# A change to a kernel

A Trainium2 kernel in Tile for eight cores. Each change is traced through the code before it is run; then its result is given, and at the end why.

## The inputs

From the reference program:

~~~python
D_MODEL = 1024
BATCH = 1
SEQ = 256
DEPTH = 2
DEC_BATCH = 1
DEC_SEQ = 256
PAST_LEN = 128
BRANCH_WIDTH = 512
N_BRANCHES = 5
DIFF_HEADS = 4
DIFF_HEAD_DIM = 64
DIFF_V_DIM = 128
PARTIAL_ROPE_DIM = DIFF_HEAD_DIM // 4
ROPE_THETA = 500000.0
SC_KERNEL = 3
CONF_KERNEL = 31
MLA_HEADS = 4
MLA_NOPE = 64
MLA_ROPE = 32
MLA_V = 128
MLA_Q_RANK = 256
MLA_KV_RANK = 128
MLA_ROPE_THETA = 10000.0
MEM_HEADS = 4
MEM_HEAD_DIM = 128
N_MEM = 256
Q_BLOCK = 128
EPS = 1e-6
IN_SPLITS = (
    DIFF_HEADS * 2 * DIFF_HEAD_DIM, DIFF_HEADS * 2 * DIFF_HEAD_DIM, DIFF_HEADS * DIFF_V_DIM, BRANCH_WIDTH,
    BRANCH_WIDTH, BRANCH_WIDTH, BRANCH_WIDTH, BRANCH_WIDTH,
    2 * BRANCH_WIDTH, BRANCH_WIDTH,
    MLA_Q_RANK, MLA_KV_RANK, MLA_ROPE, BRANCH_WIDTH,
    MEM_HEADS * MEM_HEAD_DIM, BRANCH_WIDTH,
    N_BRANCHES * D_MODEL,
)
IN_COLS = sum(IN_SPLITS)
kernel_name = "hybrid_parallel_gated_encoder"
_drawn_inputs = setup_float32
def setup_float32(seed: int = 0) -> dict:
    key = jax.random.key(0)
    ks = jax.random.split(key, 32)
    f32 = jnp.float32
    n = lambda k, shape, s=1.0: (jax.random.normal(k, shape, f32) * s)
    gain = lambda k, shape: 1.0 + 0.02 * jax.random.normal(k, shape, f32)
    return {
        "x_prompt": n(ks[0], (BATCH, SEQ, D_MODEL)),
        "x_sample": n(ks[1], (DEC_BATCH, DEC_SEQ, D_MODEL)),
        "mem_prompt": n(ks[2], (BATCH, N_MEM, D_MODEL)),
        "mem_sample": n(ks[3], (DEC_BATCH, N_MEM, D_MODEL)),
        "norm_pre": gain(ks[4], (DEPTH, D_MODEL)),
        "w_in": n(ks[5], (DEPTH, D_MODEL, IN_COLS), D_MODEL ** -0.5),
        "diff_lambda": n(ks[6], (DEPTH, 4, DIFF_HEAD_DIM), 0.1),
        "diff_subln": gain(ks[7], (DEPTH, DIFF_V_DIM)),
        "sconv_w": n(ks[8], (DEPTH, SC_KERNEL, BRANCH_WIDTH), SC_KERNEL ** -0.5),
        "conf_dw_w": n(ks[9], (DEPTH, CONF_KERNEL, BRANCH_WIDTH), CONF_KERNEL ** -0.5),
        "conf_dw_b": n(ks[10], (DEPTH, BRANCH_WIDTH), 0.02),
        "conf_ln_g": gain(ks[11], (DEPTH, BRANCH_WIDTH)),
        "conf_ln_b": n(ks[12], (DEPTH, BRANCH_WIDTH), 0.02),
        "mla_q_norm": gain(ks[13], (DEPTH, MLA_Q_RANK)),
        "mla_w_uq": n(ks[14], (DEPTH, MLA_Q_RANK, MLA_HEADS * (MLA_NOPE + MLA_ROPE)), MLA_Q_RANK ** -0.5),
        "mla_kv_norm": gain(ks[15], (DEPTH, MLA_KV_RANK)),
        "mla_w_ukv": n(ks[16], (DEPTH, MLA_KV_RANK, MLA_HEADS * (MLA_NOPE + MLA_V)), MLA_KV_RANK ** -0.5),
        "mem_norm": gain(ks[17], (DEPTH, D_MODEL)),
        "mem_w_kv": n(ks[18], (DEPTH, D_MODEL, 2 * MEM_HEADS * MEM_HEAD_DIM), D_MODEL ** -0.5),
        "w_branch": n(ks[19], (DEPTH, N_BRANCHES, BRANCH_WIDTH, D_MODEL), BRANCH_WIDTH ** -0.5),
        "w_out": n(ks[20], (DEPTH, D_MODEL, D_MODEL), D_MODEL ** -0.5),
        "norm_post": gain(ks[21], (DEPTH, D_MODEL)),
    }
def setup_float32(seed=0):
    import zlib
    import numpy as np
    out = dict(_drawn_inputs(seed))
    spreads = {}
    factors = {'diff_subln': 11.534,
     'conf_dw_b': 2.847,
     'conf_ln_g': 14.619,
     'conf_ln_b': 30.85,
     'mla_q_norm': 8.0,
     'mla_kv_norm': 8.0,
     'mem_norm': 8.0}
    for name, (base, spread) in spreads.items():
        noise = np.random.default_rng([zlib.crc32(name.encode()), seed]).standard_normal(out[name].shape)
        drawn = base * np.exp(spread * noise) if base else spread * noise
        out[name] = __import__('jax').numpy.asarray(drawn.astype(out[name].dtype))
    for name, factor in factors.items():
        out[name] = (out[name] * factor).astype(out[name].dtype)
    return out
def setup_inputs():
    return {k: jnp.asarray(v).astype(jnp.bfloat16) for k, v in setup_float32(0).items()}
~~~

## The kernel

This version passes the check below. Parts that the changes do not touch are left out, as marked.

~~~python
import math
from contextlib import ExitStack
import numpy as np
import concourse.bass as bass
from concourse import mybir
from concourse.kernels.custom_comms.operand import DstId, remote_transfer
from concourse.kernels.custom_comms.subchip_allgather import plan
from concourse.libnrt import PhysicalAddress, get_dma_mask_from_physical, logical_to_physical_core_id
BF = mybir.dt.bfloat16
HF = mybir.dt.float16
F32 = mybir.dt.float32
AF = mybir.ActivationFunctionType
ALU = mybir.AluOpType
AX = mybir.AxisListType
P = 128
T = 256
D = 1024
# ... lines 18 to 23 left out
def _rope_consts():
# ... lines 25 to 45 left out
    gsum = (np.arange(P)[:, None] % 32 == np.arange(P)[None, :] % 32).astype(np.float32) / D
# ... lines 47 to 50 left out
        kernel = _Kernel(tc, ins, outs, es)
        with tc.manual_schedule():
            kernel.run()
class _Kernel:
    DOUBLE = ("ga", "gb", "bc", "bx")
    def __init__(self, tc, ins, outs, es):
# ... lines 57 to 61 left out
        self.cst = es.enter_context(tc.sbuf_pool(name="cst", bufs=1))
        self.w1 = es.enter_context(tc.sbuf_pool(name="w1", bufs=1))
        self.wk = es.enter_context(tc.sbuf_pool(name="wk", bufs=2))
# ... lines 65 to 71 left out
        self.S = [dict(), dict()]
        self.flight = []
    def load_x(self, pre):
        x = self.cst.tile([P, 2, 2, T], BF, name=f"own_{pre}")
        for t in range(2):
            for j, n in enumerate(("prompt", "sample")):
                src = self.ins[f"{pre}_{n}"][0].rearrange("(t r i) c -> t r i c", t=2, r=4)[t][bass.ds(self.q, 1)]
                self.nc.sync.dma_start(out=x[:, j, t, :], in_=src.rearrange("o i (g c) -> (o g) i c", g=4))
        return x
    def mine(self, x):
        return x[:, bass.ds(self.st, 1), :, :].rearrange("p a t c -> p (a t) c")
    def load_gain(self):
        self.rows = self.cst.tile([64, 2, P], BF, name="rows")
# ... lines 85 to 93 left out
    def small_loads(self):
        ins, cst = self.ins, self.cst
        qs = bass.ds(self.q * P, P)
        one = lambda ap: ap.rearrange("l (o c) -> o l c", o=1)
        self.rowz = cst.tile([4, 2, P], BF, name="rowz")
        self.gp = cst.tile([P, 2, T], BF, name="gp")
        self.dl = cst.tile([P, 2, 4 * 64], BF, name="dl")
# ... lines 101 to 109 left out
    def hold(self, ap):
        n = self.nheld = getattr(self, "nheld", -1) + 1
        if n == 0:
            self.token = self.cst.tile([1, 128], BF, name="token")
        self.nc.sync.dma_start(out=self.token[0:1, n:n + 1], in_=ap if ap.dtype == BF else ap.bitcast(BF))
    def prep_gain(self, li):
        nc = self.nc
        ps = self.pt.tile([P, 8, P], BF, name="tr")
        nc.tensor.transpose(ps[:, 0, 0:8], self.rows[0:8, li, :], self.identb[0:8, 0:8])
        g = self.cst.tile([P, 8], F32, name=f"gn{li}")
        nc.vector.tensor_copy(g[:], ps[:, 0, 0:8])
        self.S[li]["gn"] = g
# ... lines 122 to 125 left out
    def paced(self, t, src):
# ... lines 127 to 130 left out
        next(self.smalls, None)
    def load_win(self, li, *names):
        cols = dict(ga=C_A, gb=C_B, bc=B_C, bx=B_X, aq=A_Q, ak=A_K, av=A_V, bb=B_B, bz=B_Z, eq=E_Q, cz=C_Z, az=A_Z, dz=D_Z, ez=E_Z)
        for n in names:
            self.wload(li, n, self.ins["w_in"][li], [P, 8, P], bass.ds(self.q * P + cols[n], P))
    def load_latent(self, li):
        self.wload(li, "cq", self.ins["w_in"][li], [P, 8, 416], slice(D_CQ, D_CQ + 416))
    def load_heads(self, li):
# ... lines 139 to 143 left out
    def load_late(self, li):
        for i in range(5):
            self.wload(li, f"g{i}", self.ins["w_in"][li], [P, 8, T], bass.ds(self.q * T + GATES + i * D, T))
        for i in range(5):
            self.wload(li, f"b{i}", self.ins["w_branch"][li][i], [P, 4, T], bass.ds(self.q * T, T))
        t = self.w1.tile([P, 2, D], BF, name="wo")
        self.W[li]["o"] = t
        self.paced(t, self.ins["w_out"][li][bass.ds(self.q * T, T), :].rearrange("(m p) c -> p m c", p=P))
    def rsqrt(self, out, ss, scale):
        nc, (n, m) = self.nc, out.shape
        v = self.sm.tile([P, m], F32, name=f"rv{m}")
        if scale == 1.0:
            nc.vector.tensor_scalar(out=v[0:n], in0=ss, scalar1=EPS, scalar2=None, op0=ALU.add)
        else:
            nc.vector.tensor_scalar(out=v[0:n], in0=ss, scalar1=scale, scalar2=EPS, op0=ALU.mult, op1=ALU.add)
        nc.gpsimd.tensor_tensor(out=out, in0=v[0:n], in1=self.mhalf[0:n, 0:m], op=ALU.pow)
    def row_ss(self, xs, scale):
        nc, n = self.nc, len(xs)
# ... lines 162 to 167 stand in the diff
        nc, n = self.nc, ss.shape[1]
        st = self.pt.tile([P, 512], F32, name="st", tag="tr")
        nc.tensor.matmul(st[:, 0:n], lhsT=self.gsum[:], rhs=ss[:], start=True, stop=True)
        r = self.sm.tile([P, n], F32, name=f"rowr{n}", bufs=3)
        self.rsqrt(r[:], st[:, 0:n], 1.0)
# ... lines 173 to 182 stand in the diff
        for dst, gain in pairs:
            nc.vector.tensor_tensor(out=dst.rearrange("p (g j) i -> p j g i", j=2),
                                    in0=ps[:, 0:2, :].rearrange("p j (g i) -> p j g i", g=4),
                                    in1=gain.rearrange("p (g j) -> p j g", j=2).unsqueeze(3).to_broadcast([P, 2, 4, 32]), op=ALU.mult)
    def prep_first(self, li):
        nc, cst, sl = self.nc, self.cst, self.S[li]
        ps = self.pt.tile([P, 8, P], BF, name="tr")
        nc.tensor.transpose(ps[:, 0, 0:45], self.rows[0:45, li, :], self.identb[0:45, 0:45])
        cv = cst.tile([P, 45], F32, name=f"cv{li}")
        nc.vector.tensor_copy(cv[:], ps[:, 0, 0:45])
        cvd = cst.tile([P, 34], BF, name=f"cvd{li}")
        nc.vector.tensor_scalar_mul(cvd[:, 0:31], cv[:, 8:39], 0.5)
        nc.vector.tensor_copy(cvd[:, 31:34], cv[:, 39:42])
        cvf = cst.tile([P, 34], F32, name=f"cvf{li}")
        nc.vector.tensor_copy(cvf[:], cvd[:])
        sl.update(gl=cv[:, 42:45], dg=cst.tile([P, 34, P], BF, name="dg", bufs=1), cvd=cvd, cvf=cvf)
    def prep_small(self, li):
        nc, cst, sl = self.nc, self.cst, self.S[li]
# ... lines 201 to 203 left out
        dv = cst.tile([P, 4], F32, name=f"dv{li}")
# ... lines 205 to 207 left out
        gph = cst.tile([P, T], BF, name=f"gph{li}")
        nc.vector.tensor_scalar_mul(gph[:], self.gp[:, li, :], 0.5)
        sl.update(dv=dv, gph=gph)
    def diag_act(self, li, a, b):
        sl = self.S[li]
        for j in range(a, b):
            self.nc.scalar.activation(out=sl["dg"][:, j, :], in_=self.identb, func=AF.Copy, scale=sl["cvf"][:, j:j + 1])
    def diag(self, li, a, b, eng=None):
        sl = self.S[li]
        (eng or self.nc.gpsimd).tensor_tensor(out=sl["dg"][:, a:b, :], in0=self.identb.unsqueeze(1).to_broadcast([P, b - a, P]),
                                              in1=sl["cvd"][:, a:b].unsqueeze(2).to_broadcast([P, b - a, P]), op=ALU.mult)
    def prep_lam(self, li):
        nc, sm, sl = self.nc, self.sm, self.S[li]
# ... lines 221 to 224 left out
        for a in range(2):
            nc.vector.scalar_tensor_tensor(out=j[:], in0=dl[:, 2 * a], scalar=1.0, in1=dl[:, 2 * a + 1],
                                           op0=ALU.mult, op1=ALU.mult, accum_out=acc[:, a:a + 1])
        ex = sm.tile([P, 2], F32, name="dle")
        nc.scalar.activation(out=ex[:], in_=acc[:], func=AF.Exp)
        lam = self.cst.tile([P, 1], F32, name=f"lam{li}")
# ... lines 231 to 236 left out
    def projT(self, w, rhs):
        ps = self.pp.tile([P, 512], F32, name="pj")
        o = ps[:, 0:T]
        self.proj(w, rhs, o)
        return o
    def tokmajor(self, lhs, rhs_of_k, nk, name):
# ... lines 243 to 247 left out
        v = self.wk.tile([P, 2, P], HF, name=name, bufs=1)
# ... lines 249 to 255 left out
    def rope_dve(self, raw, rp, n, cos, sin):
        nc = self.nc
        o = self.wk.tile([P, 2, T], HF, name="qk", bufs=1)
        t1 = self.wk.tile([P, 2, T], HF, name="qkt", bufs=1)
        bc = lambda tab: tab[0:n].unsqueeze(1).to_broadcast([n, 2, T])
        nc.vector.tensor_tensor(out=o[0:n], in0=raw[0:n], in1=bc(cos), op=ALU.mult)
        nc.vector.tensor_tensor(out=t1[0:n], in0=rp[0:n], in1=bc(sin), op=ALU.mult)
        nc.vector.tensor_tensor(out=o[0:n], in0=o[0:n], in1=t1[0:n], op=ALU.add)
# ... lines 264 to 268 left out
    def normed(self, p, r):
        pn = self.wk.tile([P, 2, T], HF, name="pn")
        for t in range(2):
            self.nc.vector.tensor_scalar(out=pn[:, t, :], in0=p[:, t, :], scalar1=r[:, t:t + 1], scalar2=None, op0=ALU.mult)
        return pn
    def scores(self, qT, kT, scale):
        nc = self.nc
        sp = self.pa.tile([P, 2, T], F32, name="at")
        for t in range(2):
            nc.tensor.matmul(sp[:, t, :], lhsT=qT[:, t * P:(t + 1) * P], rhs=kT, start=True, stop=True)
        m = self.sm.tile([P, 2], F32, name="m")
        nc.vector.reduce_max(m[:], sp[:], axis=AX.X)
        nm = self.sm.tile([P, 2], F32, name="nm")
        nc.vector.tensor_scalar_mul(nm[:], m[:], -scale)
        p = self.wk.tile([P, 2, T], HF, name="p", bufs=3)
        ssum = self.sm.tile([P, 2], F32, name="ssum", bufs=4)
        for t in range(2):
            nc.scalar.activation(out=p[:, t, :], in_=sp[:, t, :], func=AF.Exp, bias=nm[:, t:t + 1], scale=scale,
                                 accum_out=ssum[:, t:t + 1])
        return p, ssum
    def transp(self, a):
        nc = self.nc
        ps = self.pt.tile([P, 8, P], HF, name="tr")
        for t in range(2):
            for kt in range(2):
                nc.tensor.transpose(ps[:, kt * 2 + t, :], a[:, t, kt * P:(kt + 1) * P], self.ident)
        o = self.wk.tile([P, 2, T], HF, name="aT")
        nc.scalar.copy(out=o[:].rearrange("p a b -> p (a b)"), in_=ps[:, 0:4, :].rearrange("p a b -> p (a b)"))
        return o
    def silu2(self, li, name, hT):
        return self.silu2_tail(name, self.projT(self.W[li][name], hT))
    def silu2_tail(self, name, ps):
        nc = self.nc
        th = self.wk.tile([P, T], BF, name="th")
        nc.scalar.activation(out=th[:], in_=ps, func=AF.Tanh, scale=0.5)
        o = self.wk.tile([P, T], BF, name=f"s2{name}", bufs=1)
        nc.vector.scalar_tensor_tensor(out=o[:], in0=th[:], scalar=1.0, in1=ps, op0=ALU.add, op1=ALU.mult)
        return o
# ... lines 307 to 312 left out
    def settle(self):
        if self.unread:
            self.cc.wait_inc(self.done, 16 * len(self.unread), acquire_for_writing=self.unread, block_collective=True)
        self.unread = []
    def send4(self, cc, slot, dst, src, sem):
        done = self.sent(src)
        for arm in self.tc.SwitchCoreId([mybir.EngineType.Pool], n=128):
            me = plan(4, arm.node_id_4 & 1)[arm.pa.phys]
            cc.remote_dma_fused([remote_transfer(dst_ids=self.to(w.dst), dma_engine_mask=w.engines, remote_sem=sem.sem,
                                                 src=src, dst=slot(me.rank)) for w in me.writes], local_sem=done)
        cc.wait_inc(sem, 16, acquire=[dst], expected_ns=2200)
    def scatter4(self, cc, dst, src, sem):
        for arm in self.tc.SwitchCoreId([mybir.EngineType.Pool], n=128):
            pl = plan(4, arm.node_id_4 & 1)
            me = pl[arm.pa.phys]
            transfers = []
            for w in me.writes:
                rd = pl[w.dst].rank
                engines = [e for e in range(16) if w.engines >> e & 1]
                for g in range(4):
                    transfers.append(remote_transfer(
                        dst_ids=self.to(w.dst), dma_engine_mask=1 << engines[g], remote_sem=sem.sem,
                        src=src[32 * rd:32 * rd + 32, g * T:(g + 1) * T], dst=dst[32 * g:32 * g + 32, me.rank, :]))
            cc.remote_dma_fused(transfers)
        cc.wait_inc(sem, 16, acquire=[dst], expected_ns=2200)
    def send_rank0(self, cc, dst, src, sem):
        for arm in self.tc.SwitchCoreId([mybir.EngineType.Pool], n=128):
            r8 = arm.logical % 8
            p0 = logical_to_physical_core_id(arm.logical - r8, arm.node_id_4 & 1, trn_type="TRN2")
            mask = get_dma_mask_from_physical(arm.pa.phys, p0)
            engines = [e for e in range(16) if mask >> e & 1][:8]
            st, r = r8 // 4, r8 % 4
            cc.remote_dma_fused([remote_transfer(
                dst_ids=self.to(p0), dma_engine_mask=(1 << engines[2 * g]) | (1 << engines[2 * g + 1]), remote_sem=sem.sem,
                src=src[32 * g:32 * g + 32, :], dst=dst[32 * r:32 * r + 32, st, g * T:(g + 1) * T]) for g in range(4)])
            if r8 == 0:
                cc.wait_inc(sem, 64, acquire=[dst], expected_ns=2200)
    def run(self):
        nc, tc, cst, ev = self.nc, self.tc, self.cst, self.ev
        c1, c2 = _rope_consts()
        self.evf = [ev.tile([P, 2, D], BF, name=f"evf{t}") for t in range(2)]
        self.mhalf = cst.tile([P, 8], F32, name="mhalf")
        nc.vector.memset(self.mhalf[:], -0.5)
        warm = cst.tile([P, 1], F32, name="warm")
        nc.scalar.activation(out=warm[:], in_=self.mhalf[:, 0:1], func=AF.Exp)
# ... lines 358 to 370 stand in the diff
        self.cosd, self.sind = table[:, tb:tb + T], table[:, tb + T:tb + 2 * T]
        self.cosm, self.sinm = table[:, tb + 2 * T:tb + 3 * T], table[:, tb + 3 * T:tb + 4 * T]
        self.load_latent(0)
        self.load_first()
        self.load_win(0, "gb")
        self.mrows = cst.tile([8, 2, P], BF, name="mrows")
        self.nc.sync.dma_start(out=self.mrows[:], in_=self.ins["mem_norm"].rearrange("l (k c) -> k l c", c=P))
        self.ownm = self.load_x("mem")
        idb = cst.tile([P, P], BF, name="identb")
        nc.vector.tensor_copy(idb[:], self.ident)
        self.identb = idb[:]
        self.gsum = cst.tile([P, P], F32, name="gsum")
        nc.vector.tensor_copy(self.gsum[:], idn[:, P:2 * P])
        self.evh = ev.tile([P, 8, 8, 32], HF, name="evh")
        self.evm = [ev.tile([P, 8, 8, 32], HF, name=f"evm{li}") for li in range(2)]
        self.evc = ev.tile([P, 4, 4, 2, 32], HF, name="evlat")
        self.evs = ev.tile([P, 4, 4], F32, name="evs")
        self.evx = [ev.tile([P, 4, T], BF, name=f"ev{n}") for n in "abcde"]
        self.evz = [ev.tile([P, 4, T], BF, name=f"evz{t}") for t in range(2)]
        shared = [e[:] for e in [self.evh, *self.evm, self.evc, self.evs, *self.evx, *self.evz, *self.evf]]
        with tc.collective(replica_groups=GROUP, shared_outs=shared, sems=28) as cc:
            self.cc, self.sem, self.unread = cc, iter(cc.sems), []
            self.done = next(self.sem)
            self.hs = cst.tile([P, 2, 8, 32], HF, name="hs")
            self.prep_gain(0)
# ... lines 396 to 403 stand in the diff
            self.load_win(0, "ga", "bc", "bx", "aq", "ak")
            nc.sync.dma_start(out=table[:], in_=nc.inline_tensor(c2, name="ktable")[:])
            self.load_win(0, "av")
            self.load_heads(0)
            self.load_win(0, "bz", "bb")
            self.load_win(0, "az")
            self.load_mem_w(0)
            self.load_win(0, "dz", "eq", "ez", "cz")
# ... lines 412 to 414 left out
        for t in range(2):
            for s in range(2):
                nc.sync.dma_start(out=self.outs[s][0, t * P:(t + 1) * P, :], in_=self.evf[t][:, s, :])
    def send_rows(self, dst, src):
        cc, sem, done = self.cc, next(self.sem), self.sent(src[:])
        for arm in self.tc.SwitchCoreId([mybir.EngineType.Pool], n=128):
            me = plan(4, arm.node_id_4 & 1)[arm.pa.phys]
            transfers = []
            for w in me.writes:
                engines = [e for e in range(16) if w.engines >> e & 1]
                for t in range(2):
                    transfers.append(remote_transfer(
                        dst_ids=self.to(w.dst), dma_engine_mask=(1 << engines[2 * t]) | (1 << engines[2 * t + 1]), remote_sem=sem.sem,
                        src=src[:, t].rearrange("p k i -> p (k i)"), dst=dst[:, 4 * t + me.rank].rearrange("p k i -> p (k i)")))
            cc.remote_dma_fused(transfers, local_sem=done)
        cc.wait_inc(sem, 16, acquire=[dst[:]], expected_ns=2600)
    def H(self, t=None):
        a, b = (0, 8) if t is None else (4 * t, 4 * t + 4)
        return lambda k: self.evh[:, a:b, k, :]
    def contiguous(self, src, name):
        c = self.wk.tile([P, 8, 2, P], HF, name=name, bufs=1)
# ... lines 436 to 439 left out
    def mem_a(self):
        nc = self.nc
        gm = []
        for li in range(2):
            ps = self.pt.tile([P, 8, P], BF, name="tr")
            nc.tensor.transpose(ps[:, 0, 0:8], self.mrows[:, li, :], self.identb[0:8, 0:8])
            gm.append(self.cst.tile([P, 8], F32, name=f"gm{li}"))
            nc.vector.tensor_copy(gm[li][:], ps[:, 0, 0:8])
        x = self.mine(self.ownm)
        return x, gm, self.row_rms([x[:, t, :] for t in range(2)], 1.0)
# ... lines 450 to 456 stand in the diff
        mc = self.contiguous(self.evm[li], "tokc")
        kep = self.projT(self.W[li]["mk"], lambda k: self.evm[li][:, :, k, :])
        ke = self.wk.tile([P, T], HF, name="ke", bufs=1)
        self.nc.scalar.copy(out=ke[:], in_=kep)
        return mc, ke
    def mem_v(self, li, mc):
# ... lines 463 to 466 left out
    def latent_mm(self, li, ps, t):
        for k in range(8):
            self.nc.tensor.matmul(ps[32 * t:32 * t + 32, 0:416], lhsT=self.hs[:, t, k, :], rhs=self.W[li]["cq"][:, k, :],
                                  start=(k == 0), stop=(k == 7))
    def latent_a(self, li, ps):
        nc, wk, sm, gl = self.nc, self.wk, self.sm, self.S[li]["gl"]
        jk = wk.tile([P, 384], BF, name="jk", tag="junk")
        ss = sm.tile([P, 2], F32, name="ss2")
        nc.scalar.activation(out=jk[0:64, 0:256], in_=ps[0:64, 0:256], func=AF.Square, scale=1.0 / 16, accum_out=ss[0:64, 0:1])
        nc.scalar.activation(out=jk[0:64, 256:384], in_=ps[0:64, 256:384], func=AF.Square, scale=1.0 / math.sqrt(128.0),
                             accum_out=ss[0:64, 1:2])
        r = sm.tile([P, 2], F32, name="r2")
        self.rsqrt(r[0:64], ss[0:64], 1.0)
        c = wk.tile([P, 416], HF, name="cn", bufs=1)
        nc.scalar.copy(out=c[0:64, 384:416], in_=ps[0:64, 384:416])
        nc.vector.tensor_scalar(out=c[0:64, 0:256], in0=ps[0:64, 0:256], scalar1=r[0:64, 0:1], scalar2=None, op0=ALU.mult)
        nc.vector.tensor_scalar(out=c[0:64, 256:384], in0=ps[0:64, 256:384], scalar1=r[0:64, 1:2], scalar2=None, op0=ALU.mult)
        return c
    def latent_b(self, li, c):
        nc, wk, gl = self.nc, self.wk, self.S[li]["gl"]
        tp = self.pt.tile([P, 8, P], HF, name="tr")
# ... lines 488 to 490 left out
        cs = wk.tile([P, 4, 64], HF, name="cs", bufs=1)
        nc.vector.memset(cs[:, 3, :], 0.0)
        nc.vector.tensor_tensor(out=cs[:, 0:3, :], in0=tp[:, 0:3, 0:64], in1=gl.unsqueeze(2).to_broadcast([P, 3, 64]),
                                op=ALU.mult)
        nc.scalar.copy(out=cs[64:96, 3, :], in_=tp[64:96, 3, 0:64])
        view = self.evc[:].rearrange("p r s t i -> p r (s t i)")
        self.send4(self.cc, lambda r: view[:, r, :], self.evc[:], cs[:].rearrange("p s t -> p (s t)"), next(self.sem))
    def lat(self, s, n=P):
        return self.evc[0:n, :, s, :, :].rearrange("p r t i -> p t r i")
    def out_rows(self, li, t, yb):
        nc, w = self.nc, self.W[li]
        zb = self.wk.tile([P, D], BF, name="zb", bufs=1)
        for h in range(2):
            zp = self.pp.tile([P, 512], F32, name="pj")
            for m in range(2):
                nc.tensor.matmul(zp[:], lhsT=yb[:, m * P:(m + 1) * P], rhs=w["o"][:, m, h * 512:(h + 1) * 512],
                                 start=(m == 0), stop=(m == 1))
            (nc.scalar.copy if h == 0 else nc.vector.tensor_copy)(out=zb[:, h * 512:(h + 1) * 512], in_=zp[:])
        return zb
    def post_a1(self, li, t):
# ... lines 511 to 536 stand in the diff
    def layer(self, li):
        nc, tc, wk, sm, cc = self.nc, self.tc, self.wk, self.sm, self.cc
        w, sl = self.W[li], self.S[li]
        evs, evx = self.evs, self.evx
        H = self.H()
        v32 = lambda ap: ap.rearrange("p (t r i) -> p t r i", t=2, r=4)
        names = (("gb", "ga"), ("bc", "bx"), ("aq", "ak"))
        pairs = [None] * 3
        def pair(n, t=None):
            if pairs[n] is None:
                pairs[n] = self.pp.tile([P, 2, T], F32, name="pr", tag="pj")
            for j in range(2):
                o = pairs[n][:, j, :] if t is None else pairs[n][:, j, t * P:(t + 1) * P]
                self.proj(w[names[n][j]], self.H(t), o)
        hc = wk.tile([P, 8, 2, P], HF, name="tokc", bufs=1)
# ... lines 552 to 554 left out
        def va_mm(ps, t):
            for k in range(8):
                nc.tensor.matmul(ps[:, t * P:(t + 1) * P], lhsT=hc[:, k, t, :], rhs=w["av"][:, k, :], start=(k == 0), stop=(k == 7))
        def va_out(ps):
            va = wk.tile([P, 2, P], HF, name="va", bufs=1)
            nc.scalar.copy(out=va[:].rearrange("p a b -> p (a b)"), in_=ps[:, 0:T])
            return va
        cin = wk.tile([P, T + 30], HF, name="cin", bufs=1)
        bin_ = wk.tile([P, T + 2], BF, name="bin", bufs=1)
        raw = wk.tile([P, 2, T], HF, name="raw")
        def pair_c():
            gb, ga = pairs[0][:, 0, :], pairs[0][:, 1, :]
            th = wk.tile([P, T], BF, name="th")
            nc.scalar.activation(out=th[:], in_=gb, func=AF.Tanh, scale=0.5)
            nc.vector.scalar_tensor_tensor(out=cin[:, 15:15 + T], in0=th[:], scalar=1.0, in1=ga, op0=ALU.add, op1=ALU.mult)
        def pair_b():
            bcs = wk.tile([P, T], BF, name="bcs", bufs=1)
            nc.scalar.copy(out=bcs[:], in_=pairs[1][:, 0, :])
            nc.vector.tensor_tensor(out=bin_[:, 1:1 + T], in0=bcs[:], in1=pairs[1][:, 1, :], op=ALU.mult)
# ... lines 574 to 576 left out
            nc.vector.memset(bin_[:, 0:1], 0.0)
            nc.vector.memset(bin_[:, T + 1:T + 2], 0.0)
        lps = self.po.tile([P, 512], F32, name="po")
        if li == 0:
            for t in range(2):
                self.latent_mm(li, lps, t)
            self.prep_first(0)
# ... lines 584 to 618 stand in the diff
            self.latent_mm(li, lps, 1)
            lat = self.latent_a(li, lps)
            pair(0, 1)
            self.latent_b(li, lat)
            pair_c()
            pair(1, 1)
            pair_b()
            pair(2, 1)
            nc.scalar.copy(out=raw[:], in_=pairs[2][:])
# ... lines 628 to 630 left out
        dg = sl["dg"]
        ups = self.po.tile([P, 512], F32, name="po")
        def conv(a, b):
            for j in range(a, b):
                nc.tensor.matmul(ups[:, 0:T], lhsT=dg[:, j, :], rhs=cin[:, j:j + T], start=(j == 0), stop=(j == 30))
        conv(0, 8)
# ... lines 637 to 642 stand in the diff
            self.prep_lam(1)
        dv, lam = sl["dv"], sl["lam"]
        conv(8, 31)
        u = wk.tile([P, T], HF, name="u", bufs=1)
        u2 = wk.tile([P, T], BF, name="u2", bufs=1)
        if li == 0:
# ... lines 649 to 654 left out
        nc.vector.tensor_tensor(out=u2[:], in0=u[:], in1=u[:], op=ALU.mult)
        bz = self.silu2(li, "bz", H)
        bb = self.projT(w["bb"], H)
# ... lines 658 to 668 left out
        self.send4(cc, lambda r: evs[:, r, :], evs[:], stm[:], next(self.sem))
        bbz = wk.tile([P, T], BF, name="bbz", bufs=1)
        nc.vector.scalar_tensor_tensor(out=bbz[:], in0=bb, scalar=0.5, in1=bz[:], op0=ALU.mult, op1=ALU.mult)
        omb = wk.tile([P, T], BF, name="omb", bufs=1)
        nc.vector.tensor_tensor(out=omb[:], in0=bbz[:], in1=sb_ps[:, 0:T], op=ALU.mult)
        self.send4(cc, lambda r: evx[1][:, r, :], evx[1][:], omb[:], next(self.sem))
# ... lines 675 to 680 left out
        rawd = wk.tile([P, 2, T], HF, name="raw")
        nc.vector.tensor_copy(v32(rawd[64:96, 1, :]), self.evc[64:96, :, 3, :, :].rearrange("p r t i -> p t r i"))
        ckv = wk.tile([P, T], HF, name="ckv", bufs=1)
# ... lines 684 to 686 left out
        az_ps = self.projT(w["az"], H)
        rs = [self.recip(s) for p, s in pr]
        lr = sm.tile([P, 2], F32, name="lr")
        nc.vector.tensor_scalar(out=lr[:], in0=rs[1][:], scalar1=lam[:], scalar2=None, op0=ALU.mult)
        acomb = wk.tile([P, 2, T], HF, name="acomb", bufs=1)
        for t in range(2):
            tmp = wk.tile([P, T], HF, name="atmp")
            nc.vector.tensor_scalar(out=tmp[:], in0=pr[1][0][:, t, :], scalar1=lr[:, t:t + 1], scalar2=None, op0=ALU.mult)
            nc.vector.scalar_tensor_tensor(out=acomb[:, t, :], in0=pr[0][0][:, t, :], scalar=rs[0][:, t:t + 1],
                                           in1=tmp[:], op0=ALU.mult, op1=ALU.subtract)
        rp = self.rope_mm(rawd, 96, self.rotm)
        az = self.silu2_tail("az", az_ps)
# ... lines 699 to 706 stand in the diff
            ke, ve = self.kv1
# ... lines 708 to 713 stand in the diff
            for kt in range(2):
                nc.tensor.matmul(oa[:, t * P:(t + 1) * P], lhsT=aT[:, kt, t * P:(t + 1) * P], rhs=va[:, kt, :],
                                 start=(kt == 0), stop=(kt == 1))
        ssa = sm.tile([P, 2], F32, name="ssa")
        jka = wk.tile([P, T], BF, name="jka", tag="junk")
        for t in range(2):
            nc.scalar.activation(out=jka[:, t * P:(t + 1) * P], in_=oa[:, t * P:(t + 1) * P], func=AF.Square,
                                 accum_out=ssa[:, t:t + 1])
        sts = wk.tile([P, 4], F32, name="sts", bufs=1)
        nc.vector.tensor_reduce(out=sts[:], in_=evs[:].rearrange("p r f -> p f r"), axis=AX.X, op=ALU.add)
        mv = wk.tile([P, 4], F32, name="mvv", bufs=1)
        nc.vector.tensor_scalar_mul(mv[:], sts[:], 1.0 / 512)
        var = wk.tile([P, 2], F32, name="var", bufs=1)
        nc.vector.tensor_tensor(out=var[:], in0=mv[:, 0:2], in1=mv[:, 0:2], op=ALU.mult)
        nc.vector.tensor_sub(var[:], mv[:, 2:4], var[:])
# ... lines 729 to 737 stand in the diff
        self.rsqrt(ra[:], ssa[:], 1.0 / 128)
        on = wk.tile([P, T], HF, name="on", bufs=1)
        for t in range(2):
            nc.vector.tensor_scalar(out=on[:, t * P:(t + 1) * P], in0=oa[:, t * P:(t + 1) * P], scalar1=ra[:, t:t + 1],
                                    scalar2=None, op0=ALU.mult)
        nc.vector.tensor_tensor(out=cols[:, 2:4], in0=cols[:, 0:2], in1=mv[:, 0:2], op=ALU.mult)
        chi = wk.tile([P, 4], BF, name="chi", bufs=1)
# ... lines 745 to 753 stand in the diff
            nc.tensor.matmul(bcp[:, j, :], lhsT=clo[:, j:j + 1].to_broadcast([P, P]), rhs=self.identb, start=False, stop=True)
        otp = self.pt.tile([P, 8, P], HF, name="tr")
        for t in range(2):
            nc.tensor.transpose(otp[:, t, :], on[:, t * P:(t + 1) * P], self.ident)
        un = wk.tile([P, T], F32, name="un", bufs=1)
        nc.vector.tensor_tensor(out=un[:], in0=u[:], in1=bcp[:, 0:2, :].rearrange("p a b -> p (a b)"), op=ALU.mult)
        nc.vector.tensor_tensor(out=un[:], in0=un[:], in1=bcp[:, 2:4, :].rearrange("p a b -> p (a b)"), op=ALU.subtract)
        cz = self.silu2_tail("cz", cz_ps)
        thc = wk.tile([P, T], BF, name="thc", bufs=1)
        nc.scalar.activation(out=thc[:], in_=un[:], func=AF.Tanh, scale=dv[:, 1:2], bias=dv[:, 2:3])
        oma = wk.tile([P, T], BF, name="oma", bufs=1)
        nc.vector.scalar_tensor_tensor(out=oma[:], in0=otp[:, 0:2, :].rearrange("p a b -> p (a b)"), scalar=dv[:, 0:1],
                                       in1=az[:], op0=ALU.mult, op1=ALU.mult)
        self.send4(cc, lambda r: evx[0][:, r, :], evx[0][:], oma[:], next(self.sem))
        def values(pT, v, z, i):
# ... lines 769 to 772 left out
            nc.vector.scalar_tensor_tensor(out=om[:], in0=ps[:, 0:T], scalar=0.5, in1=z[:], op0=ALU.mult, op1=ALU.mult)
# ... lines 774 to 776 left out
        def gates(t, group):
            ps = self.pp.tile([P, 512], F32, name="pj")
            for j, i in enumerate(order[group]):
                for m in range(2):
                    o = ps[:, (2 * j + m) * P:(2 * j + m + 1) * P]
                    for k in range(8):
                        nc.tensor.matmul(o, lhsT=w[f"g{i}"][:, k, m * P:(m + 1) * P], rhs=self.evh[:, 4 * t:4 * t + 4, k, :],
                                         start=(k == 0), stop=(k == 7))
            n = T * len(order[group])
            g = wk.tile([P, n], BF, name=f"tg{group}")
            nc.scalar.activation(out=g[:], in_=ps[:, 0:n], func=AF.Tanh, scale=0.5)
            if group == 0:
                nc.vector.tensor_scalar(out=g[:], in0=g[:], scalar1=1.0, scalar2=None, op0=ALU.add)
            tg[t, group] = g
        def branch(t, group):
            ps = self.pp.tile([P, 512], F32, name="pj")
            for j, i in enumerate(order[group]):
                for m in range(2):
                    o = ps[:, (2 * j + m) * P:(2 * j + m + 1) * P]
                    for k in range(4):
                        nc.tensor.matmul(o, lhsT=w[f"b{i}"][:, k, m * P:(m + 1) * P], rhs=evx[i][:, k, t * P:(t + 1) * P],
                                         start=(k == 0), stop=(k == 3))
            g = tg[t, group]
            if group == 0:
                bs = wk.tile([P, 2 * T], BF, name="bs", bufs=1)
                nc.scalar.copy(out=bs[:], in_=ps[:])
                pr = wk.tile([P, 2 * T], BF, name="prod", bufs=1)
                nc.gpsimd.tensor_tensor(out=pr[:], in0=bs[:], in1=g[:], op=ALU.mult)
                ysum[t] = wk.tile([P, T], F32, name="ysum")
                nc.gpsimd.tensor_tensor(out=ysum[t][:], in0=pr[:, 0:T], in1=pr[:, T:2 * T], op=ALU.add)
            elif group == 1:
                yt = wk.tile([P, 2 * T], F32, name="yt2", bufs=1)
                nc.vector.scalar_tensor_tensor(out=yt[:], in0=g[:], scalar=1.0, in1=ps[:], op0=ALU.add, op1=ALU.mult)
                ysum[t, 1] = wk.tile([P, T], F32, name="ysum1", bufs=1)
                nc.vector.tensor_tensor(out=ysum[t, 1][:], in0=yt[:, 0:T], in1=yt[:, T:2 * T], op=ALU.add)
                nc.vector.tensor_tensor(out=ysum[t][:], in0=ysum[t][:], in1=ysum[t, 1][:], op=ALU.add)
            else:
                yt = wk.tile([P, T], F32, name="yt")
                nc.vector.scalar_tensor_tensor(out=yt[:], in0=g[:], scalar=1.0, in1=ps[:, 0:T], op0=ALU.add, op1=ALU.mult)
                yb = wk.tile([P, T], BF, name="yb")
                nc.vector.tensor_tensor(out=yb[:], in0=ysum[t][:], in1=yt[:], op=ALU.add)
                return yb
        omd = values(pTd, vd, dz, 3)
        self.send4(cc, lambda r: evx[3][:, r, :], evx[3][:], omd[:], next(self.sem))
        re = self.recip(se)
        pne = self.normed(pe, re)
        nc.vector.tensor_scalar(out=un[:], in0=un[:], scalar1=dv[:, 1:2], scalar2=dv[:, 2:3], op0=ALU.mult, op1=ALU.add)
        uc = wk.tile([P, T], BF, name="uc", bufs=1)
        nc.vector.scalar_tensor_tensor(out=uc[:], in0=thc[:], scalar=1.0, in1=un[:], op0=ALU.add, op1=ALU.mult)
        omc = wk.tile([P, T], BF, name="omc", bufs=1)
        nc.vector.scalar_tensor_tensor(out=omc[:], in0=uc[:], scalar=0.5, in1=cz[:], op0=ALU.mult, op1=ALU.mult)
        self.send4(cc, lambda r: evx[2][:, r, :], evx[2][:], omc[:], next(self.sem))
        gates(0, 0)
        pTe = self.transp(pne)
        gates(0, 1)
        ome = values(pTe, ve, ez, 4)
        self.send4(cc, lambda r: evx[4][:, r, :], evx[4][:], ome[:], next(self.sem))
        if li == 0:
# ... lines 835 to 837 left out
            self.load_win(1, "gb")
            self.diag(1, 16, 34, nc.vector)
        gates(0, 2)
        def hold_for(ap, *loads):
            if li == 0:
                self.hold(ap)
                for f, *a in loads:
                    f(1, *a)
        branch(0, 0)
# ... lines 847 to 880 stand in the diff
~~~

## The check

Each version is built for the chip and then run in the instruction-level simulator with its race detector on. The run must end, and the outputs must be finite and agree with the reference within bounds. A version can fail by a data race, a semaphore race, a deadlock, NaN or inf, wrong values, a read of memory that it has not written, or a refusal by the build. The simulator fills memory that was never written with NaN and refuses most reads of bytes that still belong to an earlier tile. Tile gives a tile its slot at its first write; tiles of one tag take their slots in the order in which the code first writes them, while other ready work may be reordered; a deadlock over slots is found when the kernel is built.

## Change 1, to the kernel above

~~~diff
--- before.py
+++ after.py
@@ -162,6 +162,10 @@
         ss = self.sm.tile([P, n], F32, name=f"rowss{n}")
         for t, x in enumerate(xs):
             jk = self.wk.tile([P, T], BF, name="rowjk", tag="junk")
+            if t == 1:
+                nc.vector.scalar_tensor_tensor(out=jk[:], in0=x, scalar=scale * scale, in1=x, op0=ALU.mult, op1=ALU.mult,
+                                               accum_out=ss[:, t:t + 1])
+                continue
             nc.scalar.activation(out=jk[:], in_=x, func=AF.Square, scale=scale, accum_out=ss[:, t:t + 1])
         return ss
     def row_r(self, ss):
@@ -173,10 +177,12 @@
         return r
     def row_rms(self, xs, scale):
         return self.row_r(self.row_ss(xs, scale))
-    def rows_T(self, x, r, pairs):
+    def rows_hb(self, x, r):
+        hb = self.wk.tile([P, T], HF, name="hb")
+        self.nc.vector.tensor_scalar(out=hb[:], in0=x, scalar1=r, scalar2=None, op0=ALU.mult)
+        return hb
+    def rows_T(self, hb, pairs):
         nc = self.nc
-        hb = self.wk.tile([P, T], HF, name="hb")
-        nc.vector.tensor_scalar(out=hb[:], in0=x, scalar1=r, scalar2=None, op0=ALU.mult)
         ps = self.pt.tile([P, 8, P], HF, name="tr")
         for j in range(2):
             nc.tensor.transpose(ps[:, j, :], hb[:, j * P:(j + 1) * P], self.ident)
@@ -358,13 +364,13 @@
         self.ones = cst.tile([P, 1], BF, name="ones")
         nc.vector.memset(self.ones[:], 1.0)
         for t in range(2):
-            nc.vector.memset(self.evf[t][:], 0.0)
+            nc.gpsimd.memset(self.evf[t][:], 0.0)
+        own = self.load_x("x")
         idn = cst.tile([P, 2 * P], HF, name="idn")
         nc.sync.dma_start(out=idn[:], in_=nc.inline_tensor(c1, name="kident")[:])
         self.ident = idn[:, 0:P]
         self.load_gain()
         self.smalls = iter(())
-        own = self.load_x("x")
         table = cst.tile([P, 2 * P + 4 * T], HF, name="table")
         tb = 2 * P
         self.rotd, self.rotm = table[:, 0:P], table[:, P:tb]
@@ -396,8 +402,9 @@
             x = self.mine(own)
             self.x = [x[:, t, :] for t in range(2)]
             r = self.row_rms(self.x, 1.0)
+            hb = [self.rows_hb(self.x[t], r[:, t:t + 1]) for t in range(2)]
             for t in range(2):
-                self.rows_T(self.x[t], r[:, t:t + 1], [(self.hs[:, t], self.S[0]["gn"][:])])
+                self.rows_T(hb[t], [(self.hs[:, t], self.S[0]["gn"][:])])
             self.send_rows(self.evh, self.hs)
             self.hold(self.hs[0:1, 1, 7, 31:32])
             self.smalls = self.small_loads()
@@ -450,7 +457,7 @@
     def mem_b(self, x, gm, r):
         self.ms = [self.wk.tile([P, 2, 8, 32], HF, name=f"ms{li}", bufs=1) for li in range(2)]
         for t in range(2):
-            self.rows_T(x[:, t, :], r[:, t:t + 1], [(self.ms[li][:, t], gm[li][:]) for li in range(2)])
+            self.rows_T(self.rows_hb(x[:, t, :], r[:, t:t + 1]), [(self.ms[li][:, t], gm[li][:]) for li in range(2)])
         for li in range(2):
             self.send_rows(self.evm[li], self.ms[li])
     def mem_k(self, li):
@@ -511,26 +518,28 @@
         sp = self.pa.tile([P, 512], F32, name="sp", tag="at")
         for r in range(4):
             self.nc.tensor.matmul(sp[:, 0:T], lhsT=self.identb, rhs=self.evz[t][:, r, :], start=(r == 0), stop=(r == 3))
-        self.sp = sp, self.row_ss([sp[:, 0:T]], 0.5)
+        ss = self.row_ss([sp[:, 0:T]], 0.5)
+        sg = self.wk.tile([P, T], F32, name="sg", tag="yt")
+        self.nc.vector.tensor_tensor(out=sg[:], in0=sp[:, 0:T], in1=self.S[li]["gph"][:], op=ALU.mult)
+        self.sg = sg, ss
     def post_a2(self, li, t):
         nc, wk = self.nc, self.wk
-        sp, ss = self.sp
+        sg, ss = self.sg
         rz = self.row_r(ss)
-        zr = wk.tile([P, T], F32, name="zr", tag="yt")
-        nc.vector.scalar_tensor_tensor(out=zr[:], in0=sp[:, 0:T], scalar=rz[:], in1=self.S[li]["gph"][:], op0=ALU.mult, op1=ALU.mult)
         if li == 1:
-            fin = wk.tile([P, T], BF, name="fin")
-            nc.vector.tensor_tensor(out=fin[:], in0=self.x[t], in1=zr[:], op=ALU.add)
-            self.send_rank0(self.cc, self.evf[t][:], fin, next(self.sem))
-            return
-        x1 = self.cst.tile([P, T], F32, name=f"x1_{t}")
-        nc.vector.tensor_tensor(out=x1[:], in0=self.x[t], in1=zr[:], op=ALU.add)
-        self.x[t] = x1[:]
-        self.ssn = self.row_ss([x1[:]], 1.0)
-    def post_a3(self, li, t):
+            o = wk.tile([P, T], BF, name="fin")
+        else:
+            o = self.cst.tile([P, T], F32, name=f"x1_{t}")
+        nc.vector.scalar_tensor_tensor(out=o[:], in0=sg[:], scalar=rz[:], in1=self.x[t], op0=ALU.mult, op1=ALU.add)
+        if li == 1:
+            self.send_rank0(self.cc, self.evf[t][:], o, next(self.sem))
+        self.x[t] = o[:]
+    def post_ss(self, t):
+        self.ssn = self.row_ss([self.x[t]], 1.0)
+    def post_a3(self):
         self.rnext = self.row_r(self.ssn)
     def post_b(self, t):
-        self.rows_T(self.x[t], self.rnext[:], [(self.hs[:, t], self.S[1]["gn"][:])])
+        self.rows_T(self.rows_hb(self.x[t], self.rnext[:]), [(self.hs[:, t], self.S[1]["gn"][:])])
         view = self.evh[:].rearrange("p a k i -> p a (k i)")
         self.send4(self.cc, lambda r: view[:, 4 * t + r, :], self.evh[:, 4 * t:4 * t + 4],
                    self.hs[:, t].rearrange("p k i -> p (k i)"), next(self.sem))
@@ -584,35 +593,33 @@
             lat = self.latent_a(li, lps)
             pads()
             pair(0)
-            mem = self.mem_a()
             self.latent_b(li, lat)
             pair_c()
             self.diag(0, 0, 9)
             self.diag(0, 18, 26, nc.vector)
             pair(1)
-            self.mem_b(*mem)
             self.diag(0, 9, 18)
             pair_b()
             self.diag(0, 26, 34, nc.vector)
-            self.prep_first(1)
-            self.prep_gain(1)
             hcopy(0)
             hcopy(1)
             pair(2)
             nc.scalar.copy(out=raw[:], in_=pairs[2][:])
+            mem = self.mem_a()
         else:
+            self.post_a1(0, 1)
             self.latent_mm(li, lps, 0)
             pads()
-            self.post_a1(0, 1)
+            self.post_a2(0, 1)
+            self.post_ss(1)
             pair(0, 0)
-            self.post_a2(0, 1)
+            self.post_a3()
             pair(1, 0)
-            self.post_a3(0, 1)
-            pair(2, 0)
             self.post_b(1)
             self.hold(self.hs[0:1, 1, 7, 31:32])
-            self.load_win(1, "eq", "ez", "cz")
+            self.load_win(1, "bz", "bb", "az", "dz", "eq", "ez", "cz")
             self.load_late(1)
+            pair(2, 0)
             hcopy(0)
             vps = self.pa.tile([P, 512], F32, name="vps", tag="at")
             va_mm(vps, 0)
@@ -637,6 +644,9 @@
         rp = self.rope_mm(raw, P, self.rotd)
         qk = self.rope_dve(raw, rp, P, self.cosd, self.sind)
         if li == 0:
+            self.mem_b(*mem)
+            self.prep_first(1)
+            self.prep_gain(1)
             self.prep_small(0)
             self.prep_small(1)
             self.prep_lam(0)
@@ -699,8 +709,6 @@
         qkd = self.rope_dve(rawd, rp, 96, self.cosm, self.sinm)
         vd = self.tokmajor(lambda k, t: ckv[:, t * P:(t + 1) * P], lambda k: w["ukv"][:, 0, 64:192], 1, "vd")
         dz_ps = self.projT(w["dz"], H)
-        aT = self.transp(acomb)
-        dz = self.silu2_tail("dz", dz_ps)
         if li == 0:
             mc, ke = self.mem_k(0)
         else:
@@ -708,6 +716,9 @@
         eqp = self.projT(w["eq"], H)
         eq = wk.tile([P, T], HF, name="eq", bufs=1)
         nc.scalar.copy(out=eq[:], in_=eqp)
+        aT = self.transp(acomb)
+        dz = self.silu2_tail("dz", dz_ps)
+        ez_ps = self.projT(w["ez"], H)
         pd, sd = self.scores(qkd[0:96, 0, :], qkd[0:96, 1, :], 96.0 ** -0.5)
         oa = self.po.tile([P, 512], F32, name="po")
         for t in range(2):
@@ -729,9 +740,9 @@
         cols = wk.tile([P, 4], F32, name="cols", bufs=1)
         self.rsqrt(cols[:, 0:2], var[:], 1.0)
         pe, se = self.scores(eq[:], ke[:], 128.0 ** -0.5)
-        ez_ps = self.projT(w["ez"], H)
         if li == 0:
             ve = self.mem_v(0, mc)
+        ez = self.silu2_tail("ez", ez_ps)
         rd = self.recip(sd)
         pnd = self.normed(pd, rd)
         ra = sm.tile([P, 2], F32, name="ra")
@@ -745,9 +756,8 @@
         nc.vector.tensor_copy(chi[:], cols[:])
         clo = wk.tile([P, 4], BF, name="clo", bufs=1)
         nc.vector.tensor_sub(clo[:], cols[:], chi[:])
+        cz_ps = self.projT(w["cz"], H)
         pTd = self.transp(pnd)
-        ez = self.silu2_tail("ez", ez_ps)
-        cz_ps = self.projT(w["cz"], H)
         bcp = self.pa.tile([P, 4, P], F32, name="at")
         for j in range(4):
             nc.tensor.matmul(bcp[:, j, :], lhsT=chi[:, j:j + 1].to_broadcast([P, P]), rhs=self.identb, start=True, stop=False)
@@ -847,34 +857,28 @@
         branch(0, 1)
         gates(1, 0)
         yb = branch(0, 2)
-        gates(1, 2)
+        gates(1, 1)
         zb = self.out_rows(li, 0, yb)
         self.settle()
         self.scatter4(cc, self.evz[0][:], zb, next(self.sem))
         hold_for(zb[0:1, D - 1:D], (self.load_win, "ga", "bc", "bx", "aq"))
+        branch(1, 0)
+        branch(1, 1)
+        gates(1, 2)
+        yb = branch(1, 2)
+        self.post_a1(li, 0)
         if li == 0:
-            branch(1, 0)
-            gates(1, 1)
-            branch(1, 1)
-            self.post_a1(li, 0)
-            yb = branch(1, 2)
+            self.post_a2(0, 0)
+        zb = self.out_rows(li, 1, yb)
+        self.scatter4(cc, self.evz[1][:], zb, next(self.sem))
+        if li == 0:
+            self.post_ss(0)
             mc, ke = self.mem_k(1)
-            self.post_a2(li, 0)
-            zb = self.out_rows(li, 1, yb)
-            self.post_a3(li, 0)
-            self.scatter4(cc, self.evz[1][:], zb, next(self.sem))
-            hold_for(zb[0:1, D - 1:D], (self.load_win, "ak", "av"), (self.load_heads,), (self.load_win, "bz", "bb"))
+            self.post_a3()
             self.kv1 = ke, self.mem_v(1, mc)
             self.post_b(0)
-            hold_for(self.hs[0:1, 0, 7, 31:32], (self.load_win, "az", "dz"))
+            hold_for(self.hs[0:1, 0, 7, 31:32], (self.load_win, "ak", "av"), (self.load_heads,))
         else:
-            branch(1, 0)
-            gates(1, 1)
-            branch(1, 1)
-            yb = branch(1, 2)
-            self.post_a1(1, 0)
-            zb = self.out_rows(li, 1, yb)
-            self.scatter4(cc, self.evz[1][:], zb, next(self.sem))
             self.post_a2(1, 0)
             self.post_a1(1, 1)
             self.post_a2(1, 1)
~~~

### Trace

1. The diff, in order.
- `row_ss`: for t == 1 the squares go to VectorE with `accum_out`; tag "junk", tile `rowss{n}`.
- `rows_T` is split into `rows_hb` and `rows_T`; tag "hb", two slots.
- `run`: the `evf` memsets move to GpSimd; `load_x("x")` goes ahead of the identity load; both `hb` tiles are made before the transposes.
- `mem_b`: follows the new signatures.
- `post_a1`, `post_a2`: a new SBUF tile `sg`, tag "yt", replaces the kept PSUM tile `sp`; `post_ss` is new and `post_a3` loses its arguments.
- Layer head: `mem_a`, `mem_b`, `prep_first(1)`, `prep_gain(1)` move later; in layer 1 `post_a1(0, 1)` goes first and the loads are regrouped.
- Layer middle: `aT`, the `dz` tail, `ez_ps`, the `ez` tail and `cz_ps` move (tags "pj", "tr").
- Layer tail: gates, branches, post steps, `scatter4` and weight loads are reordered; one hold goes.

2. `row_ss`. With n = 2, ScalarE writes `ss[:, 0:1]` and VectorE `ss[:, 1:2]`, in disjoint columns. `scale * scale` times x times x equals Square(scale·x). Is the VectorE form legal? Both inputs are the same x slice, so their start quadrants are equal, and `accum_out` is F32 as in `prep_lam`. The n = 1 callers (`post_a1`, `post_ss`) have only t = 0 and stay on ScalarE, so PSUM is never given twice to VectorE, a case the Trainium skill's PSUM page says reads the second input as zeros. Closed.

3. `rows_hb`. The first call makes hb[0] and hb[1]; "hb" has the pool's `bufs=2`. Does a third first write come while both are needed? `rows_T(hb[0])` and `rows_T(hb[1])` read them before `mem_b` asks for another. In `mem_b` each hb is read by its own `rows_T` at once. All three visible callers pass (hb, pairs).

4. `evf` memset on GpSimd. This is SBUF, bf16, and legal there. Who else writes `evf`? Only `send_rank0`, at the end of layer 1, long after the collective opens with `evf` among `shared_outs`. A remote fin depends on rows that this core sent inside that collective. The idn load and `own` are independent sync DMAs, and every reader of `ident` comes later.

5. `sg`. `sg = sp * gph`, in0 F32 PSUM, in1 bf16 SBUF: one PSUM input. Then `o = sg * rz + x`; before it was sp·rz·gph, then + x, so the algebra is unchanged. Is `gph` written? `prep_small(0)` and `prep_small(1)` run in layer 0's middle, before the first `post_a1`. Tag "yt", F32 [P, 256], two slots: layer 0 writes yt in `branch(0,2)`, yt in `branch(1,2)`, then sg. The first yt has been read into yb by then, so its slot is free. Next is sg for (0,1) at layer 1's head, after `post_a2(0,0)` read the former. In layer 1, sg(1,0) is read by `post_a2(1,0)` before sg(1,1). No stall.
For li == 1, `self.x[t]` is still x1 when in1 is read; the reassignment comes after it. `fin` has two slots for two uses.

6. Moved mem block. Could `mem_b` now come after a reader of `evm[0]`? Its first reader is `mem_k(0)`, much later than the rope, and `send_rows` ends with `cc.wait_inc(sem, 16, acquire=[dst[:]], ...)`. `next(self.sem)` is still drawn in one program order on all cores, and the number of sends is unchanged, so 28 is not exceeded. The blocking wait on Pool needs only peers reaching their own `mem_b`; they reach it without this core's later work. `ms` sources are still collected before layer 0's `settle`.
`prep_first(1)` gives `S[1]["cvd"]` and `gl`: `diag(1, 16, 34)` is at layer 0's end, so it comes after. Its "dg" tile (bufs=1) is first written after `conv(8, 31)` read the old one. `prep_gain(1)` precedes `post_b(0)`. `mem`'s r, tag rowr2, has no other n = 2 claimant in between.

7. "pj" slots, whose count is not printed. Is there a cycle in the middle? Layer 1 keeps pairs[0], pairs[1] and pairs[2] live together in the old code (`pair(0,0)`, `pair(1,0)`, `pair(2,0)` before any `pair_c`), so at least three slots exist. New middle: dz_ps live, kep (layer 0) copied to ke, eqp copied to eq, then the dz tail, then ez_ps. With three slots even in strict rotation ez_ps takes dz_ps's slot, whose reader is already written. ez_ps stays over `mem_v`, whose lines are left out; the old code also had ez_ps live over it. cz_ps follows the ez tail and is read before `values`. Between them `pTd` uses "tr" and `bcp` "at".
At layer 1's head `sp` is now released within `post_a1`, earlier than before, so `vps` gains room.

8. Layer tail. Gates: (1,0), (1,1), then branch (1,0), (1,1), gates (1,2), branch (1,2). Each `tg[t, group]` is made before it is read, and each `tg{group}` tag has two slots. `ysum[1]` is set by group 0 before groups 1 and 2.
Pool order in layer 0: `post_a2(0,0)`'s pow, the `scatter4` wait on evz[1], then `post_a3`'s pow. Do peers need this core's `post_b(0)` to scatter evz[1]? No, zb(1) uses layer 0's data, so no circular wait arises.
zb (bufs=1): `post_a1(li, 0)` still precedes the second `out_rows` in both layers. `scatter4` has no local semaphore, and its source protection is as the collective gives it; the printed diff removes no wait. The dropped `hold_for(zb...)` only read zb to pace loads.

9. Remote overwrites. Can a peer write evz[0] for layer 1 while this core reads layer 0's? The reads feed sg and ss, then x1, then `post_b(0)`, which the peer must receive first. For evz[1] the chain goes through `post_b(1)`. evh[0:4] is overwritten by a peer only after that peer has evz[0] from this core, whose zb needs all `gates(0, *)`; evh[4:8] likewise after `gates(1, *)`, since `gates(1, 2)` precedes zb(1). evx is read by `branch(1, 2)` before scatter evz[1], which a peer's layer 1 sends need. The hs rewrites come after `settle`, as hs was in its list.

10. Weight loads. Names for layer 1, in the printed lines: gb; ga, bc, bx, aq; ak, av, heads; bz, bb, az, dz, eq, ez, cz; late. None is lost. ak and av are loaded before `pair(2, 0)` and `va_mm`; bz and later ones are loaded in layer 1's head before `silu2(li, "bz", H)`. wo is reloaded after the last `out_rows` of layer 0.

11. Weighing. No fault stands. The riskiest new access is the early release of `sp` with `sg` in tag "yt", closed by `post_a2` reading sg before the next first write. The remaining doubt lies in left-out lines (slot counts of "tr" and "at", `mem_v`). The forecast is a pass.

Verdict before the run: it passes the check (chance of passing: 84 in 100).

### Result

The version passed the check.

## Why change 1 passed

A near version failed with a data race:

~~~text
concourse.bass_interp.WorkerRaceCondition: Worker process crashed during simulation: 1 (exit code 1)
Worker 1 raised bass_rust.RaceCondition: Multi-core race on evf0_130: prior op issued by core 0, current op issued by core 6 (detected on core 0)
WRITE(evf0_130) without proper synchronization with prior op WRITE(evf0_130) which is core 0 Pool instruction #11, but this WRITE is only synchronized with core 0 Pool instructions through #4.
Prior Instruction I-1013 :  PL Memset out=[dt.bfloat16@evf0_130_set:[[2048, 128], [1, 2048]]] mode=Const constant=0  layer=timed_kernel
[cut]
~~~

From that version to this one:

~~~diff
--- before.py
+++ after.py
@@ -364,4 +364,6 @@
         self.ones = cst.tile([P, 1], BF, name="ones")
         nc.vector.memset(self.ones[:], 1.0)
+        for t in range(2):
+            nc.gpsimd.memset(self.evf[t][:], 0.0)
         own = self.load_x("x")
         idn = cst.tile([P, 2 * P], HF, name="idn")
@@ -646,6 +648,4 @@
             self.prep_first(1)
             self.prep_gain(1)
-            for t in range(2):
-                nc.gpsimd.memset(self.evf[t][:], 0.0)
             self.prep_small(0)
             self.prep_small(1)
~~~

The easiest place to break was the moved `evf` memset. `nc.gpsimd.memset(self.evf[t][:], 0.0)` writes a buffer that peers later overwrite through `send_rank0`, whose destination is `self.evf[t][:]` on rank 0. A remote write is ordered only behind what the receiving core had done before something the sender has waited for. In the passing version the memsets stand before `own = self.load_x("x")`, hence before `with tc.collective(replica_groups=GROUP, shared_outs=shared, sems=28)`, where `evf` is among `shared_outs`; likely that opening is the order that carries them to the peers.

The near version differs only in placing the same two memsets after `self.prep_gain(1)` in layer 0, inside the collective. There the message reports core 0's `PL Memset` on `evf0_130`, Pool instruction #11, against a write issued by core 6 that "is only synchronized with core 0 Pool instructions through #4". The message does not name core 6's instruction; it is likely the `send_rank0` of `fin`. So the rule, from the message, is that a local initialisation of a remotely written buffer must lie within what the remote writer is synchronized with. Later sends by core 0 do not carry the late memset to core 6. In the code as printed the sends inside a layer go by `plan(4, ...)`, among four cores, and in `send_rank0` `st, r = r8 // 4, r8 % 4` gives core 0 st = 0 and core 6 st = 1, so the two are in different groups of four.

The other risk, `sp` replaced by `sg`, is closed by `post_a2` reading `sg` before the next "yt" tile is written.

On a chip. No chip run of this version is shown, and a pass in the simulator leaves that open.

The trace in hindsight. The forecast was right. Step 4 decided it: it named `evf` in `shared_outs` before the sends. Its added reason, "A remote fin depends on rows that this core sent inside that collective", is false for the senders with st = 1: as printed, the row sends go by `plan(4, ...)` among four cores, so core 6 gets no rows from core 0. The near version shows it: its memset also precedes sends by core 0, yet core 6 was synchronized only through Pool #4. Step 7's "at least three slots exist" holds as a lower bound: the old layer 1 kept three `pr` tiles of tag "pj" live together. Step 6 is false in "The blocking wait on Pool", and step 8 in placing "the `scatter4` wait on evz[1]" in the Pool order: a `cc.wait_inc` on one of `cc.sems`, as here, without `block_collective=True` executes nothing and itself holds no engine, and this core's later accesses to the buffers in `acquire` wait for the count. Their conclusion that no circular wait arises still stands. Step 7 rested on left-out lines (slot counts, `mem_v`); the pass settles those doubts for the simulator only.

To carry over. When moving the initialisation of a buffer that another core writes remotely, check that it stays ahead of the synchronization the remote writer has with this core, such as the opening of the collective that shares it, and not merely ahead of some later send.
